# A change to a kernel

A Trainium2 kernel in raw Bass. Each change is traced through the code before it is run; then its result is given, and at the end why.

## The inputs

From the reference program:

~~~python
D_MODEL = 1024
BATCH = 1
SEQ = 512
DEPTH = 1
W_A = 512
A_GROUPS = 8
A_CONV = 3
W_B = 1024
LRU_HEADS = 8
LRU_HEAD_DIM = W_B // LRU_HEADS
B_CONV = 4
LRU_C = 8.0
W_C = 512
POOL_WINDOWS = (2, 4, 8, 16)
POOL_GROUPS = len(POOL_WINDOWS)
POOL_GROUP_DIM = W_C // POOL_GROUPS
N_BRANCH = 3
SPLITS = [W_A, 2 * W_A, 3 * W_A, 3 * W_A + W_B, 3 * W_A + 2 * W_B,
          3 * W_A + 2 * W_B + W_C, 3 * W_A + 2 * W_B + W_C + D_MODEL,
          3 * W_A + 2 * W_B + W_C + 2 * D_MODEL]
IN_COLS = 3 * W_A + 2 * W_B + W_C + N_BRANCH * D_MODEL
N_GROUPS = 4
EXPERTS_PER_GROUP = 4
N_EXPERTS = N_GROUPS * EXPERTS_PER_GROUP
TOP_K = 2
D_EXPERT = 512
EPS = 1e-6
kernel_name = "hybrid_conv_lru_pool_hmoe"
_drawn_inputs = setup_inputs
def setup_inputs(seed: int = 0) -> dict:
    key = jax.random.key(seed)
    ks = jax.random.split(key, 32)
    def nrm(k, shape, scale):
        return jax.random.normal(k, shape, jnp.float32) * scale
    L, D = DEPTH, D_MODEL
    u = jax.random.uniform(ks[12], (L, W_B), jnp.float32, minval=0.9, maxval=0.999)
    sig = u ** (1.0 / LRU_C)
    lam = jnp.log(sig) - jnp.log1p(-sig)
    return {
        "x": nrm(ks[0], (BATCH, SEQ, D), 1.0),
        "norm1_g": 1.0 + nrm(ks[1], (L, D), 0.02),
        "w_in": nrm(ks[2], (L, D, IN_COLS), D ** -0.5),
        "conv_a_w": nrm(ks[3], (L, A_CONV, W_A), A_CONV ** -0.5),
        "w_a_out": nrm(ks[4], (L, W_A, D), W_A ** -0.5),
        "conv_b_w": nrm(ks[5], (L, B_CONV, W_B), B_CONV ** -0.5),
        "conv_b_b": nrm(ks[6], (L, W_B), 0.01),
        "lru_wa": nrm(ks[7], (L, LRU_HEADS, LRU_HEAD_DIM, LRU_HEAD_DIM), LRU_HEAD_DIM ** -0.5),
        "lru_ba": nrm(ks[8], (L, LRU_HEADS, LRU_HEAD_DIM), 0.01),
        "lru_wx": nrm(ks[9], (L, LRU_HEADS, LRU_HEAD_DIM, LRU_HEAD_DIM), LRU_HEAD_DIM ** -0.5),
        "lru_bx": nrm(ks[10], (L, LRU_HEADS, LRU_HEAD_DIM), 0.01),
        "lru_lambda": lam,
        "w_b_out": nrm(ks[11], (L, W_B, D), W_B ** -0.5),
        "pool_w": nrm(ks[13], (L, POOL_GROUPS, POOL_GROUP_DIM, POOL_GROUP_DIM), POOL_GROUP_DIM ** -0.5),
        "pool_scale": 1.0 + nrm(ks[14], (L, W_C), 0.02),
        "w_c_out": nrm(ks[15], (L, W_C, D), W_C ** -0.5),
        "w_o": nrm(ks[16], (L, D, D), D ** -0.5),
        "norm2_g": 1.0 + nrm(ks[17], (L, D), 0.02),
        "router_grp_w": nrm(ks[18], (L, D, N_GROUPS), D ** -0.5),
        "router_grp_b": nrm(ks[19], (L, N_GROUPS), 0.01),
        "router_exp_w": nrm(ks[20], (L, D, N_EXPERTS), D ** -0.5),
        "router_exp_b": nrm(ks[21], (L, N_EXPERTS), 0.01),
        "moe_w1": nrm(ks[22], (L, N_EXPERTS, D, D_EXPERT), D ** -0.5),
        "moe_w3": nrm(ks[23], (L, N_EXPERTS, D, D_EXPERT), D ** -0.5),
        "moe_w2": nrm(ks[24], (L, N_EXPERTS, D_EXPERT, D), D_EXPERT ** -0.5),
        "final_g": 1.0 + nrm(ks[25], (D,), 0.02),
    }
def setup_inputs(seed=0):
    import zlib
    import numpy as np
    out = dict(_drawn_inputs(seed))
    spreads = {}
    factors = {'lru_ba': 64.0,
     'lru_bx': 64.0,
     'pool_scale': 10.815,
     'router_grp_b': 19.173,
     'router_exp_b': 35.441,
     'final_g': 7.87,
     'conv_b_b': 4.33,
     'norm2_g': 3.691}
    for name, (base, spread) in spreads.items():
        noise = np.random.default_rng([zlib.crc32(name.encode()), seed]).standard_normal(out[name].shape)
        drawn = base * np.exp(spread * noise) if base else spread * noise
        out[name] = __import__('jax').numpy.asarray(drawn.astype(out[name].dtype))
    for name, factor in factors.items():
        out[name] = (out[name] * factor).astype(out[name].dtype)
    return out
~~~

## The kernel

This version passes the check below. Parts that the changes do not touch are left out, as marked.

~~~python
from contextlib import ExitStack
import concourse.bass as bass
from concourse import mybir
P = 128
SEQ, D = 512, 1024
TT = SEQ // P
KD = D // P
NE, NG, EPG = 16, 4, 4
DE = 512
N = 512
RAW_SLOTS = 6
SUB_SLOTS = 4
EXTRAS = 7
SLOTS = (NE + EXTRAS) * P
# ... lines 15 to 22 left out
MUL, ADD, SUB = ALU.mult, ALU.add, ALU.subtract
# ... lines 24 to 32 left out
TITLES = []
# ... lines 34 to 36 left out
JOB = {t: i for i, t in enumerate(TITLES)}
SUBS, CHUNK_OF_JOB = [], []
# ... lines 39 to 44 left out
MIX_CHUNKS, MIX_SUBS = _c, len(SUBS)
SUBS_BEFORE = [sum(1 for s in SUBS if s[0] < j) for j in range(NJ + 1)]
assert MIX_SUBS == SUBS_BEFORE[NJ]
ROWS = {}
# ... lines 49 to 51 left out
    ROWS[_name] = _r
    _r += _n
NROWS = _r
def trunk(nc, x, norm1_g, w_in, conv_a_w, w_a_out, conv_b_w, conv_b_b, lru_wa, lru_ba, lru_wx,
# ... lines 56 to 58 left out
    out_rows = out.rearrange("b (t p) d -> (b t) p d", p=P)
# ... lines 60 to 66 left out
    y_dram = nc.dram_tensor("expert_rows", (SLOTS, D), F32, kind="Internal").ap()
    y_blocks = y_dram.rearrange("(b p) d -> b p d", p=P)
    with ExitStack() as ctx:
        def sb(name, shape, dt=F32):
# ... lines 71 to 73 left out
        ps = ctx.enter_context(nc.psum_tensor("ps", [P, 8, N], F32))
        raw = sb("raw", [P, RAW_SLOTS, 4, N])
        w_hi = sb("w_hi", [P, SUB_SLOTS, 2, N], F32R)
        w_lo = sb("w_lo", [P, SUB_SLOTS, 2, N], F32R)
        h_hi = sb("h_hi", [P, KD, SEQ], F32R)
        h_lo = sb("h_lo", [P, KD, SEQ], F32R)
# ... lines 80 to 82 left out
        sg = sb("sg", [P, 4, SEQ])
        ta = sb("ta", [P, 4, SEQ])
        tb = sb("tb", [P, 4, SEQ])
        tc = sb("tc", [P, 4, SEQ])
        td = sb("td", [P, 4, SEQ])
        ident = sb("ident", [P, P])
        rows = sb("rows", [NROWS, P])
# ... lines 90 to 92 left out
        stat = sb("stat", [P, 8, TT])
# ... lines 94 to 96 left out
        slot_iota = sb("slot_iota", [P, P])
        w_r = sb("w_r", [P, KD, 20])
        b_r = sb("b_r", [P, 20])
        rc = sb("rc", [P, 4, TT, NE])
        r1 = sb("r1", [P, 12, TT])
        routed16 = sb("routed16", [P, TT, NE], F16)
        cnt = sb("cnt", [P, 6, NE])
        pos_i = sb("pos_i", [P, 2, TT], I32)
        pos_rel = sb("pos_rel", [P, 2, TT])
        tick = sb("tick", [P, 1], F16)
        idx = sb("idx", [P, 1], I32)
# ... lines 108 to 110 left out
        m_rows = m[:, :].rearrange("p (t d) -> p t d", d=D)
        mt = m[:, :].rearrange("p (k s) -> p k s", s=SEQ)
        flat = {n: t[:, :, :].rearrange("p a b -> p (a b)") for n, t in (("ta", ta), ("tb", tb), ("tc", tc), ("td", td))}
        norm2_row, final_row = flat["tb"][:, 0:D], flat["tb"][:, D:2 * D]
        h2_nat = [flat["td"][:, 0:D], flat["td"][:, D:2 * D]]
        h2_t = [flat["tc"][:, i * D:(i + 1) * D].rearrange("p (k s) -> p k s", s=P) for i in range(2)]
        sel = flat["ta"][:, 0:D]
# ... lines 118 to 125 stand in the diff
        job_done = sem("job_done")
        act_read, dve_read = sem("act_read"), sem("dve_read")
        named = {}
        def s(name):
            if name not in named:
                named[name] = sem(name)
            return named[name]
# ... lines 133 to 138 left out
        def dve_reads(j):
            return sum(reader[k] in ("dve", "both") for k, _, _ in JOBS[:j + 1])
        def bank(j, q):
            return 4 * (j % 2) + q
        def col(name, i):
            r = ROWS[name] + i
            return cols[:, r:r + 1]
# ... lines 146 to 154 left out
        XTRA_BASE = (MIX_CHUNKS + 6 * NE, MIX_SUBS + 12 * NE)
        @block.sync
        def _(sp):
# ... lines 158 to 201 left out
            def body(e, last=False):
                c0 = MIX_CHUNKS + 4
                turn = e - 1
                if not last:
                    for i, w in enumerate((w1_c, w1_c, w3_c, w3_c)):
                        expert_chunk(c0 + i, turn, w[e, i % 2])
                for i in range(2):
                    expert_chunk(c0 + (i if last else 4 + i), turn, w2_c[e - 1, i])
# ... lines 210 to 212 left out
            sp.wait_ge(s("extras_known"), 1)
            n_extra = sp.value_load(xtra_i[0:1, 8:9], min_val=0, max_val=EXTRAS)
            with sp.If(n_extra > 0):
                with sp.Fori(0, EXTRAS) as j:
                    with sp.If(n_extra > j):
                        e = sp.value_load(xtra_i[0:1, bass.ds(j, 1)], min_val=0, max_val=NE - 1)
                        c0 = XTRA_BASE[0]
                        for i, w in enumerate((w1_c, w1_c, w3_c, w3_c, w2_c, w2_c)):
# ... lines 221 to 227 stand in the diff
        def _(pool):
            nc.gpsimd.memset(ident[:, :], 0.0).then_inc(s("pool_step"), 1)
# ... lines 230 to 241 stand in the diff
            pool.dma_start(b_r[:, NG:20], router_exp_b.partition_broadcast(P)).then_inc(s("router_in"), 16)
            nc.gpsimd.iota(slot_iota[:, :], pattern=[[1, P]], base=0, channel_multiplier=0,
# ... lines 244 to 260 left out
            nc.gpsimd.memset(ones16[:, :], 1.0).then_inc(s("pool_step"), 1)
            pool.wait_ge(s("pool_step"), 2)
# ... lines 263 to 268 stand in the diff
            for at in range(NE * P, SLOTS, SEQ):
                pool.wait_ge(s(f"filled{at}"), 16)
            pool.wait_ge(s("y_b1_scan"), 4)
            pool.dma_start(norm2_row, norm2_g.partition_broadcast(P)).then_inc(s("norm_rows"), 16)
            pool.dma_start(final_row, final_g.rearrange("(l d) -> l d", l=1).partition_broadcast(P)).then_inc(s("norm_rows"), 16)
            pool.wait_ge(s("m_split"), 2)
            pool.dma_start(m_rows, x_rows.rearrange("t p d -> p t d")).then_inc(s("x_again"), 16)
            for t in range(TT):
                pool.wait_ge(s("h2"), t + 1)
                pool.dma_start(h2_dram[t * P:(t + 1) * P, :], h2_nat[t % 2]).then_inc(s(f"h2_out{t}"), 16)
# ... lines 279 to 284 left out
            def gather(b, tick_no, first=False):
                pool.wait_ge(s("idx_made"), b + 1)
                if not first:
                    pool.wait_ge(s("sel_turned"), b)
                carry_waits(tick_no)
# ... lines 290 to 307 stand in the diff
            with pool.If(n_extra > 0):
                with pool.Fori(0, EXTRAS) as j:
                    with pool.If(n_extra > j):
                        gather(NE + j, 2 * (NE + j))
# ... lines 312 to 323 stand in the diff
            def hi_sub(dst_slot, src, cols_n):
                nc.scalar.activation(w_hi[:, dst_slot, 0:cols_n, :], src, ACT.Copy).then_inc(hi_made, 1)
            def split_next():
                i = made[0]
                j, c, half, _ = SUBS[i]
                if JOBS[j][0].startswith("lru"):
                    act.wait_ge(s(f"lru_in{JOBS[j][1]}"), 32)
                act.wait_ge(raw_in[c % RAW_SLOTS], 16 * (c // RAW_SLOTS + 1))
                if i >= SUB_SLOTS:
                    act.wait_ge(sub_used, i - SUB_SLOTS + 1)
                t, n = mix_sub(i)
                hi_sub(i % SUB_SLOTS, t, n)
                made[0] += 1
            def split_to(j):
                while made[0] < SUBS_BEFORE[min(j + 1, NJ)]:
                    split_next()
# ... lines 340 to 342 left out
            def moe_hi(i0, turn, c0, k):
                c = c0 + k // 2
# ... lines 345 to 365 stand in the diff
                for q in range(4):
                    act.wait_ge(s(name_in), q + 1)
                    nc.scalar.activation(y_hi[:, y0 + q, :], src[:, q, :], ACT.Copy).then_inc(s(name_out), 1)
            for j, (kind, arg, n) in enumerate(JOBS):
                title = TITLES[j]
                split_to(j + 1)
                if kind == "a_c":
                    wait_job(j)
                    for q in range(4):
                        ins = nc.scalar.activation(tb[:, q, :], ps[:, bank(j, q), :], ACT.Copy).then_inc(s("a_c"), 1)
# ... lines 376 to 454 left out
                elif kind in ("b_y0", "b_y1"):
# ... lines 456 to 458 left out
                    for q in range(4):
                        nc.scalar.activation(ta[:, q, :], ps[:, bank(j, q), :], ACT.Gelu_apprx_tanh).then_inc(s(f"gelu{g}"), 1)
# ... lines 461 to 464 left out
                elif kind == "b_out":
                    act.wait_ge(job_done, JOB["gate5"] + 1)
# ... lines 467 to 473 stand in the diff
                nc.scalar.activation(flat["ta"][:, 0:D], m_rows[:, t, :], ACT.Square,
# ... lines 475 to 480 stand in the diff
                b0 = bank(JOB["w_o0"], 2 * (t % 2))
# ... lines 482 to 488 stand in the diff
            nc.scalar.activation(r1[:, 6, :], r1[:, 5, :], ACT.Exp).then_inc(s("soft_exp"), 1)
            def sel_hi(b):
                act.wait_ge(s("sel_turned"), b + 1)
                nc.scalar.activation(h_hi[:, :, 0:P], ps[:, 4:6, :].rearrange("p a (k s) -> p (a k) s", s=P),
                                     ACT.Copy).then_inc(s("sel_hi"), 1)
# ... lines 494 to 497 left out
                nc.scalar.activation(silu, ps[:, 0, :], ACT.Silu).then_inc(s("silu"), 1)
            def hid_hi(b):
# ... lines 500 to 540 stand in the diff
                with act.Fori(0, EXTRAS) as j:
# ... lines 542 to 561 left out
        def _(dve):
# ... lines 563 to 565 left out
            def link(ins):
                steps[0] += 1
                ins.then_inc(s("dve_step"), 1)
                dve.wait_ge(s("dve_step"), steps[0])
            def lo_sub(slot, src, n):
                V.tensor_tensor(w_lo[:, slot, 0:n, :], src, w_hi[:, slot, 0:n, :], SUB).then_inc(lo_made, 1)
            def split_next():
                i = made[0]
                dve.wait_ge(hi_made, i + 1)
                t, n = mix_sub(i)
                lo_sub(i % SUB_SLOTS, t, n)
                made[0] += 1
            def split_to(j):
                while made[0] < SUBS_BEFORE[min(j + 1, NJ)]:
                    split_next()
            def more(j):
                if made[0] < SUBS_BEFORE[min(j + 3, NJ)]:
                    split_next()
            def moe_lo(i0, turn, c0, k):
# ... lines 585 to 607 stand in the diff
            link(V.tensor_scalar(z, e_, 2.0, None, ADD))
            link(V.reciprocal(z, z))
# ... lines 610 to 636 left out
                        V.tensor_scalar(td[:, q, :], tc[:, q, :], col("conv_a_w", 8 + q), None, MUL).then_inc(s("conv_a"), 1)
# ... lines 638 to 648 left out
                        V.tensor_tensor(ta[:, q, :], ps[:, bank(j, q), :], td[:, q, :], MUL).then_inc(s("y_a"), 1)
# ... lines 650 to 670 left out
                        V.scalar_tensor_tensor(out=y_lo[:, 4 + q, :], in0=ps[:, bank(j, q), :], scalar=col("pool_scale", q),
                                               in1=y_hi[:, 4 + q, :], op0=MUL, op1=SUB).then_inc(s("y_c_lo"), 1)
# ... lines 673 to 758 left out
            for t in range(TT):
                dve.wait_ge(s("w_o_tile"), t + 1)
                o = m_rows[:, t, N:D]
                V.tensor_tensor(o, o, ps[:, bank(j, t), :], ADD).then_inc(s("x_mid"), 1)
                dve.wait_ge(s("sq2"), t + 1)
                V.tensor_scalar(stat[:, 1, t:t + 1], stat[:, 0, t:t + 1], 1.0 / D, EPS, MUL, ADD).then_inc(s("ms2"), 1)
                dve.wait_ge(s("root2"), t + 1)
                link(V.reciprocal(stat[:, 3, t:t + 1], stat[:, 2, t:t + 1]))
                if t >= 2:
                    dve.wait_ge(s(f"h2_out{t - 2}"), 16)
# ... lines 769 to 781 stand in the diff
            link(V.tensor_reduce(r1[:, 0, :], lg, AX_X, ALU.max))
            link(V.tensor_tensor(rt[:, 6, :, 0:NG], lg, wide(r1[:, 0, :], NG), ALU.is_equal))
# ... lines 784 to 797 left out
            V.tensor_tensor(routed16[:, :, :], rt[:, 10, :, :], rt[:, 11, :, :], ADD).then_inc(s("routed"), 1)
            V.tensor_tensor(rt[:, 13, :, 0:NG], lg, wide(r1[:, 0, :], NG), SUB)
            V.tensor_tensor(r1[:, 5, :], r1[:, 3, :], r1[:, 2, :], SUB).then_inc(s("soft_in"), 1)
# ... lines 801 to 807 stand in the diff
            V.memset(cnt[:, 3, :], 1.0)
# ... lines 809 to 814 left out
            link(V.tensor_tensor(rt[:, 12, :, :], rt[:, 12, :, :], rc[:, 3, :, :], ADD))
            link(V.tensor_tensor(rt[:, 12, :, :], rt[:, 12, :, :], rank, ADD))
# ... lines 817 to 834 stand in the diff
                V.tensor_tensor(h_lo[:, :, 0:P], ps[:, 4:6, :].rearrange("p a (k s) -> p (a k) s", s=P),
                                h_hi[:, :, 0:P], SUB).then_inc(s("sel_lo"), 1)
# ... lines 837 to 842 left out
            def hid_lo(b):
# ... lines 844 to 864 stand in the diff
            V.tensor_copy(xtra_i[:, 8:9], cnt[0:1, 2, NE - 1:NE]).then_inc(s("extras_known"), 1)
            dve.wait_ge(s("soft_exp"), 2)
            link(V.tensor_reduce(r1[:, 7, :], rt[:, 14, :, 0:NG], AX_X, ADD))
            link(V.tensor_scalar(r1[:, 8, :], r1[:, 6, :], 1.0, None, ADD))
# ... lines 869 to 907 stand in the diff
                with dve.Fori(0, EXTRAS) as j:
# ... lines 909 to 916 stand in the diff
                        hid_of(b)
                        for k in range(8, 12):
                            moe_lo(ix, j, cx, k)
                        hid_lo(b)
                        y_half(b)
# ... lines 922 to 929 stand in the diff
                        ins.then_inc(s("merged"), 1)
                dve.wait_ge(s("sq3"), t + 1)
# ... lines 932 to 938 stand in the diff
            T = nc.tensor
            def three(o, a_hi, a_lo, b_hi, b_lo, start, stop):
                T.matmul(o, a_hi, b_hi, start=start, stop=False)
                T.matmul(o, a_hi, b_lo, start=False, stop=False)
                return T.matmul(o, a_lo, b_hi, start=False, stop=stop)
            pe.wait_ge(s("ident_made"), 1)
# ... lines 945 to 951 stand in the diff
                    ins = T.transpose(ps[:, k, t * P:(t + 1) * P], m_rows[:, t, k * P:(k + 1) * P], ident[:, :])
                    if t == TT - 1:
# ... lines 954 to 965 stand in the diff
                    if dve_reads(j - 2):
                        pe.wait_ge(dve_read, dve_reads(j - 2))
# ... lines 968 to 988 left out
                if kind == "w_o" and arg == 1:
                    for t in range(TT):
                        for i in range(4):
                            if t == 0:
                                sub_ready(sub[0] + i)
                            for k in range(2):
# ... lines 995 to 997 left out
                                ins = three(ps[:, bank(j, t), :], h_hi[:, kk, c], h_lo[:, kk, c],
                                            w_hi[:, slot, k, :], w_lo[:, slot, k, :], kk == 0, kk == KD - 1)
                            if t == TT - 1:
# ... lines 1001 to 1009 stand in the diff
                elif kind == "c_out":
                    pe.wait_ge(s("y_c_lo"), 4)
                elif kind == "b_out":
                    pe.wait_ge(s("y_b0_lo"), 4)
# ... lines 1014 to 1019 stand in the diff
                        pe.wait_ge(s("m_lo"), 2 * i + 2)
                    slot = sub[0] % SUB_SLOTS
                    for k in range(2):
                        kk = 2 * i + k
                        first, last = kk == 0, kk == 2 * n - 1
                        for q in range(4):
                            c = slice(q * P, (q + 1) * P)
                            if kind == "w_o":
                                ins = three(ps[:, bank(j, q), :], h_hi[:, kk, c], h_lo[:, kk, c],
                                            w_hi[:, slot, k, :], w_lo[:, slot, k, :], first, last)
                            else:
                                ins = three(ps[:, bank(j, q), :], w_hi[:, slot, k, c], w_lo[:, slot, k, c],
                                            rhs_hi[:, y0 + kk, :], rhs_lo[:, y0 + kk, :], first, last)
                    ins.then_inc(sub_used, 1)
# ... lines 1034 to 1055 stand in the diff
                o = ps[:, rb, t * NE:(t + 1) * NE]
                for u in range(min(t + 1, TT)):
                    ins = T.matmul(o, ltri[:, :] if u == t else ones16[:, :], routed16[:, u, :],
                                   start=(u == 0), stop=(u == min(t, TT - 1)))
            ins.then_inc(s("ranked"), 1)
            def idx_sum(b, first=False):
# ... lines 1062 to 1070 stand in the diff
                if not first:
                    pe.wait_ge(s("sel_lo"), b)
                for k in range(KD):
                    ins = T.transpose(ps[:, 4 + k // 4, (k % 4) * P:(k % 4 + 1) * P], sel[:, k * P:(k + 1) * P], ident[:, :])
                ins.then_inc(s("sel_turned"), 1)
            def turn_hid(b, first=False):
                pe.wait_ge(s("hid"), b + 1)
                if not first:
                    pe.wait_ge(s("hid_lo"), b)
# ... lines 1080 to 1113 left out
            def w2_of(b, i0, turn, k0, first=False):
                pe.wait_ge(s("hid_lo"), b + 1)
                if not first:
                    pe.wait_ge(s("y_act"), b)
                    pe.wait_ge(s("y_dve"), b)
# ... lines 1119 to 1142 stand in the diff
            n_extra = pe.value_load(xtra_i[0:1, 8:9], min_val=0, max_val=EXTRAS)
            with pe.If(n_extra > 0):
# ... lines 1145 to 1172 left out
~~~

## The check

Each version is built for the chip and then run in the instruction-level simulator with its race detector on. The run must end, and the outputs must be finite and agree with the reference within bounds. A version can fail by a data race, a semaphore race, a deadlock, NaN or inf, wrong values, a read of memory that it has not written, or a refusal by the build. The simulator fills memory that was never written with NaN and refuses most reads of bytes that still belong to an earlier tile.

## Change 1, to the kernel above

~~~diff
--- before.py
+++ after.py
@@ -118,8 +118,10 @@
         hid = flat["ta"][:, D:D + DE]
         silu = flat["ta"][:, D + DE:D + 2 * DE]
         y_out = flat["tc"][:, 0:D]
-        y_got = [[flat["ta"][:, 0:D], flat["ta"][:, D:2 * D]], [flat["td"][:, 0:D], flat["td"][:, D:2 * D]]]
+        y_last = flat["td"][:, 0:D]
+        y_got = [[raw[:, t, 2 * k:2 * k + 2, :].rearrange("p a b -> p (a b)") for k in range(2)] for t in range(TT)]
         rt = sg[:, 1:3, :].rearrange("p a (b t e) -> p (a b) t e", t=TT, e=NE)
+        logit = sg[:, 3, 0:20 * TT].rearrange("p (t e) -> p t e", e=20)
         slot_of = sg[:, 0, :].bitcast(F16).rearrange("p (a s) -> p a s", s=P)
         raw_in = [sem(f"raw_in{i}") for i in range(RAW_SLOTS)]
         hi_made, lo_made, sub_used = sem("hi_made"), sem("lo_made"), sem("sub_used")
@@ -221,7 +223,7 @@
                             expert_chunk(c0 + i, j, w[e, i % 2])
             for t in range(TT):
                 sp.wait_ge(s("final_rows"), t + 1)
-                sp.dma_start(out_rows[t], y_got[t % 2][0]).then_inc(s(f"stored{t}"), 16)
+                sp.dma_start(out_rows[t], y_got[t][0]).then_inc(s(f"stored{t}"), 16)
             for t in range(TT):
                 sp.wait_ge(s(f"stored{t}"), 16)
         @block.gpsimd
@@ -230,12 +232,6 @@
             pool.wait_ge(s("pool_step"), 1)
             nc.gpsimd.affine_select(out=ident[:, :], in_=ident[:, :], compare_op=ALU.not_equal, fill=1.0, base=0,
                                     pattern=[[-1, P]], channel_multiplier=1).then_inc(s("ident_made"), 1)
-            for name, w, k in (("norm1_g", norm1_g, 8), ("conv_a_w", conv_a_w, 12), ("conv_b_w", conv_b_w, 32),
-                               ("conv_b_b", conv_b_b, 8), ("lru_ba", lru_ba, 8), ("lru_bx", lru_bx, 8),
-                               ("lru_lambda", lru_lambda, 8), ("pool_scale", pool_scale, 4)):
-                src = w if len(w.shape) == 2 else w.rearrange("l a c -> l (a c)")
-                pool.dma_start(rows[ROWS[name]:ROWS[name] + k, :],
-                               src.rearrange("l (r c) -> (l r) c", c=P)).then_inc(s("rows_in"), 16)
             pool.dma_start(w_r[:, :, 0:NG], router_grp_w[0].rearrange("(k p) g -> p k g", p=P)).then_inc(s("router_in"), 16)
             pool.dma_start(w_r[:, :, NG:20], router_exp_w[0].rearrange("(k p) g -> p k g", p=P)).then_inc(s("router_in"), 16)
             pool.dma_start(b_r[:, 0:NG], router_grp_b.partition_broadcast(P)).then_inc(s("router_in"), 16)
@@ -263,6 +259,7 @@
             nc.gpsimd.affine_select(out=ltri[:, :], in_=ones16[:, :], compare_op=ALU.is_gt, fill=0.0, base=0,
                                     pattern=[[1, P]], channel_multiplier=-1).then_inc(s("iotas"), 1)
             flat_x = x.rearrange("b t d -> (b t) d")
+            pool.wait_ge(s("y_a"), 4)
             for at in range(NE * P, SLOTS, SEQ):
                 n_rows = min(SEQ, SLOTS - at)
                 pool.dma_start(y_dram[at:at + n_rows, :], flat_x[0:n_rows, :]).then_inc(s(f"filled{at}"), 16)
@@ -290,18 +287,20 @@
                 nc.gpsimd.indirect_dma_start(out=sel, out_offset=None, in_=h2_dram[:, :],
                                              in_offset=bass.IndirectOffsetOnAxis(ap=idx[:, 0:1], axis=0)
                                              ).then_inc(s("sel_in"), 16)
-            def store(b, tick_no):
+            def store(b, tick_no, rows_of=None):
                 pool.wait_ge(s("y_act"), b + 1)
                 pool.wait_ge(s("y_dve"), b + 1)
                 carry_waits(tick_no)
-                pool.dma_start(y_blocks[b], y_out).then_inc(s("y_stored"), 16)
+                pool.dma_start(y_blocks[b], y_out if rows_of is None else rows_of).then_inc(s("y_stored"), 16)
             gather(0, 0, first=True)
             gather(1, 1)
-            with pool.Fori(1, NE - 1) as e:
-                gather(e + 1, 2 * e)
-                store(e - 1, 2 * e + 1)
+            gather(2, 2)
+            with pool.Fori(1, NE - 2) as e:
+                gather(e + 2, 2 * e + 1)
+                store(e - 1, 2 * e + 2)
+            store(NE - 3, 2 * NE - 3)
             store(NE - 2, 2 * NE - 2)
-            store(NE - 1, 2 * NE - 1)
+            store(NE - 1, 2 * NE - 1, y_last)
             pool.wait_ge(s("y_stored"), 16 * NE)
             pool.wait_ge(s("extras_known"), 1)
             n_extra = pool.value_load(xtra_i[0:1, 8:9], min_val=0, max_val=EXTRAS)
@@ -312,12 +311,10 @@
                         store(NE + j, 2 * (NE + j) + 1)
                         pool.wait_ge(s("y_stored"), 16 * (NE + 1 + j))
             for t in range(TT):
-                if t >= 2:
-                    pool.wait_ge(s(f"stored{t - 2}"), 16)
                 for k in range(2):
-                    nc.gpsimd.indirect_dma_start(out=y_got[t % 2][k], out_offset=None, in_=y_dram[:, :],
+                    nc.gpsimd.indirect_dma_start(out=y_got[t][k], out_offset=None, in_=y_dram[:, :],
                                                  in_offset=bass.IndirectOffsetOnAxis(ap=pos_i[:, k, t:t + 1], axis=0)
-                                                 ).then_inc(s(f"y_got{t % 2}{k}"), 16)
+                                                 ).then_inc(s(f"y_got{t}{k}"), 16)
         @block.scalar
         def _(act):
             made = [0]
@@ -345,21 +342,33 @@
                 act.wait_ge(raw_in[c % RAW_SLOTS], 16 * (turn + c // RAW_SLOTS + 1))
                 act.wait_ge(sub_used, 12 * turn + (i0 + k - SUB_SLOTS + 1))
                 hi_sub((i0 + k) % SUB_SLOTS, raw[:, c % RAW_SLOTS, 2 * (k % 2):2 * (k % 2) + 2, :], 2)
-            for t in range(TT):
+            for name, w, k in (("norm1_g", norm1_g, 8), ("conv_a_w", conv_a_w, 12), ("conv_b_w", conv_b_w, 32),
+                               ("conv_b_b", conv_b_b, 8), ("lru_ba", lru_ba, 8), ("lru_bx", lru_bx, 8),
+                               ("lru_lambda", lru_lambda, 8), ("pool_scale", pool_scale, 4)):
+                src = w if len(w.shape) == 2 else w.rearrange("l a c -> l (a c)")
+                act.dma_start(rows[ROWS[name]:ROWS[name] + k, :],
+                               src.rearrange("l (r c) -> (l r) c", c=P)).then_inc(s("rows_in"), 16)
+            for t in (0, 2):
                 act.wait_ge(s(f"x_in{t}"), 16)
-                nc.scalar.activation(flat["ta" if t < 2 else "tb"][:, (t % 2) * D:(t % 2 + 1) * D], m_rows[:, t, :],
+                nc.scalar.activation(flat["ta"][:, t // 2 * D:(t // 2 + 1) * D], m_rows[:, t, :],
                                      ACT.Square, accum_out=stat[:, 0, t:t + 1]).then_inc(s("sq1"), 1)
             act.wait_ge(s("ms1"), 1)
             nc.scalar.activation(stat[:, 2, :], stat[:, 1, :], ACT.Sqrt).then_inc(s("root1"), 1)
+            act.wait_ge(s("rstd1"), 1)
+            for t in (1, 3):
+                nc.scalar.activation(m_rows[:, t, :], m_rows[:, t, :], ACT.Copy, scale=stat[:, 3, t:t + 1]).then_inc(s(f"x_scaled{t}"), 1)
+            split_next()
+            split_next()
+            for k in range(KD):
+                if k == 4 or k == 6:
+                    split_next()
+                act.wait_ge(s("x_turned"), k + 1)
+                nc.scalar.activation(h_hi[:, k, :], ps[:, k, :], ACT.Identity, scale=col("norm1_g", k)).then_inc(s("h_hi"), 1)
             act.wait_ge(s("cols_made"), 1)
             lam = cols[:, ROWS["lru_lambda"]:ROWS["lru_lambda"] + KD]
             nc.scalar.activation(c8[:, 0, :], lam, ACT.Abs).then_inc(s("abs_lam"), 1)
             act.wait_ge(s("abs_lam"), 1)
             nc.scalar.activation(c8[:, 1, :], c8[:, 0, :], ACT.Exp, scale=-1.0).then_inc(s("exp_lam"), 1)
-            split_to(0)
-            for k in range(KD):
-                act.wait_ge(s("x_turned"), k + 1)
-                nc.scalar.activation(h_hi[:, k, :], ps[:, k, :], ACT.Identity, scale=col("norm1_g", k)).then_inc(s("h_hi"), 1)
             def wait_job(j):
                 act.wait_ge(job_done, j + 1)
             def hi_of(src, name_in, name_out, y0, src_wait=None):
@@ -467,7 +476,7 @@
                     for q in range(4):
                         act.wait_ge(s("m_sum"), 4 * arg + q + 1)
                         nc.scalar.activation(h_hi[:, 4 * arg + q, :], mt[:, 4 * arg + q, :], ACT.Copy).then_inc(s("m_hi"), 1)
-            for t in range(TT):
+            def root_of(t):
                 act.wait_ge(s("x_mid"), t + 1)
                 if t:
                     act.wait_ge(s("sq2"), t)
@@ -475,6 +484,7 @@
                                      accum_out=stat[:, 0, t:t + 1]).then_inc(s("sq2"), 1)
                 act.wait_ge(s("ms2"), t + 1)
                 nc.scalar.activation(stat[:, 2, t:t + 1], stat[:, 1, t:t + 1], ACT.Sqrt).then_inc(s("root2"), 1)
+            def copy_h2_t(t):
                 act.wait_ge(s("h2_turned"), t + 1)
                 if t >= 2:
                     act.wait_ge(s("logits"), t - 1)
@@ -482,7 +492,17 @@
                 nc.scalar.activation(h2_t[t % 2].rearrange("p k s -> p (k s)"),
                                      ps[:, b0:b0 + 2, :].rearrange("p a b -> p (a b)"), ACT.Copy).then_inc(s("h2_t"), 1)
             c0, i0 = MIX_CHUNKS, MIX_SUBS
-            for k in range(4):
+            root_of(0)
+            root_of(1)
+            copy_h2_t(0)
+            root_of(2)
+            copy_h2_t(1)
+            root_of(3)
+            copy_h2_t(2)
+            for k in range(2):
+                moe_hi(i0, 0, c0, k)
+            copy_h2_t(3)
+            for k in range(2, 4):
                 moe_hi(i0, 0, c0, k)
             act.wait_ge(s("soft_in"), 1)
             nc.scalar.activation(rt[:, 14, :, 0:NG], rt[:, 13, :, 0:NG], ACT.Exp).then_inc(s("soft_exp"), 1)
@@ -500,41 +520,38 @@
                 act.wait_ge(s("hid_turned"), b + 1)
                 nc.scalar.activation(h_hi[:, 0:4, P:2 * P], ps[:, 6, :].rearrange("p (k s) -> p k s", s=P),
                                      ACT.Copy).then_inc(s("hid_hi"), 1)
-            def y_half(b, first=False):
+            def y_half(b, first=False, last=False):
                 act.wait_ge(s("y"), b + 1)
-                if not first:
+                if not first and not last:
                     act.wait_ge(s("y_stored"), 16 * b)
-                nc.scalar.activation(y_out[:, 0:N], ps[:, 2, :], ACT.Copy).then_inc(s("y_act"), 1)
+                nc.scalar.activation((y_last if last else y_out)[:, 0:N], ps[:, 2, :], ACT.Copy).then_inc(s("y_act"), 1)
             sel_hi(0)
             for k in range(4, 8):
                 moe_hi(i0, 0, c0, k)
             silu_of(0, first=True)
             sel_hi(1)
             c1, i1 = MIX_CHUNKS + 4, MIX_SUBS + 8
-            def body(e, first=False, last=False):
+            for k in range(4):
+                moe_hi(i1, 0, c1, k)
+            def body(e, turn_next=True, first=False):
                 turn = e - 1
-                for k in range(4):
-                    moe_hi(i1, turn, c1, k)
-                if last:
-                    hid_hi(e - 1)
-                    y_half(e - 1)
-                    return
                 for k in range(4, 8):
                     moe_hi(i1, turn, c1, k)
                 silu_of(e)
                 hid_hi(e - 1)
                 for k in range(8, 12):
                     moe_hi(i1, turn, c1, k)
-            body(1)
-            sel_hi(2)
-            y_half(0, first=True)
+                if turn_next:
+                    sel_hi(e + 1)
+                for k in range(4):
+                    moe_hi(i1, e, c1, k)
+                y_half(e - 1, first)
+            body(1, first=True)
             with act.Fori(2, NE - 1) as e:
                 body(e)
-                sel_hi(e + 1)
-                y_half(e - 1)
-            body(NE - 1)
-            y_half(NE - 2)
-            body(NE, last=True)
+            body(NE - 1, turn_next=False)
+            hid_hi(NE - 1)
+            y_half(NE - 1, last=True)
             act.wait_ge(s("extras_known"), 1)
             n_extra = act.value_load(xtra_i[0:1, 8:9], min_val=0, max_val=EXTRAS)
             with act.If(n_extra > 0):
@@ -585,23 +602,32 @@
                 dve.wait_ge(hi_made, 12 * turn + (i0 + k + 1))
                 c = c0 + k // 2
                 lo_sub((i0 + k) % SUB_SLOTS, raw[:, c % RAW_SLOTS, 2 * (k % 2):2 * (k % 2) + 2, :], 2)
+            for t in (1, 3):
+                dve.wait_ge(s(f"x_in{t}"), 16)
+                V.tensor_tensor_reduce(out=flat["tb"][:, t // 2 * D:(t // 2 + 1) * D], in0=m_rows[:, t, :], in1=m_rows[:, t, :],
+                                       scale=1.0, scalar=0.0, op0=MUL, op1=ADD,
+                                       accum_out=stat[:, 0, t:t + 1]).then_inc(s("sq1"), 1)
             dve.wait_ge(s("sq1"), TT)
             V.tensor_scalar(stat[:, 1, :], stat[:, 0, :], 1.0 / D, EPS, MUL, ADD).then_inc(s("ms1"), 1)
             dve.wait_ge(s("root1"), 1)
-            link(V.reciprocal(stat[:, 3, :], stat[:, 2, :]))
-            for t in range(TT):
-                V.tensor_scalar(m_rows[:, t, :], m_rows[:, t, :], stat[:, 3, t:t + 1], None, MUL).then_inc(s("x_scaled"), 1)
+            V.reciprocal(stat[:, 3, :], stat[:, 2, :]).then_inc(s("rstd1"), 1)
+            dve.wait_ge(s("rstd1"), 1)
+            for t in (0, 2):
+                V.tensor_scalar(m_rows[:, t, :], m_rows[:, t, :], stat[:, 3, t:t + 1], None, MUL).then_inc(s(f"x_scaled{t}"), 1)
             dve.wait_ge(s("rows_turned"), 1)
             V.tensor_copy(cols[:, :], ps[:, 7, 0:NROWS]).then_inc(s("cols_made"), 1)
+            split_next()
+            split_next()
+            for k in range(KD):
+                if k == 4 or k == 6:
+                    split_next()
+                dve.wait_ge(s("h_hi"), k + 1)
+                V.scalar_tensor_tensor(out=h_lo[:, k, :], in0=ps[:, k, :], scalar=col("norm1_g", k),
+                                       in1=h_hi[:, k, :], op0=MUL, op1=SUB).then_inc(s("h_lo"), 1)
             dve.wait_ge(s("iotas"), 10)
             for g, w in enumerate(WINDOWS):
                 link(V.tensor_scalar(inv_cnt[:, g, :], inv_cnt[:, g, :], float(w), None, ALU.min))
             link(V.reciprocal(inv_cnt[:, :, :], inv_cnt[:, :, :]))
-            split_to(0)
-            for k in range(KD):
-                dve.wait_ge(s("h_hi"), k + 1)
-                V.scalar_tensor_tensor(out=h_lo[:, k, :], in0=ps[:, k, :], scalar=col("norm1_g", k),
-                                       in1=h_hi[:, k, :], op0=MUL, op1=SUB).then_inc(s("h_lo"), 1)
             dve.wait_ge(s("exp_lam"), 1)
             lam = cols[:, ROWS["lru_lambda"]:ROWS["lru_lambda"] + KD]
             e_, z, z2, q_ = c8[:, 1, :], c8[:, 2, :], c8[:, 3, :], c8[:, 4, :]
@@ -769,13 +795,15 @@
                     dve.wait_ge(s("h2_turned"), t - 1)
                 V.scalar_tensor_tensor(out=h2_nat[t % 2], in0=m_rows[:, t, :], scalar=stat[:, 3, t:t + 1], in1=norm2_row,
                                        op0=MUL, op1=MUL).then_inc(s("h2"), 1)
+            c0, i0 = MIX_CHUNKS, MIX_SUBS
+            for k in range(2):
+                moe_lo(i0, 0, c0, k)
             dve.wait_ge(s("router_in"), 64)
-            lg, eg = rt[:, 4, :, 0:NG], rt[:, 5, :, :]
+            lg, eg = logit[:, :, 0:NG], logit[:, :, NG:20]
             for t in range(TT):
                 dve.wait_ge(s("logits"), t + 1)
-                pb = ps[:, bank(JOB["w_o1"], t), 0:20]
-                V.tensor_tensor(rt[:, 4, t, 0:NG], pb[:, 0:NG], b_r[:, 0:NG], ADD)
-                link(V.tensor_tensor(rt[:, 5, t, :], pb[:, NG:20], b_r[:, NG:20], ADD))
+                ins = V.tensor_tensor(logit[:, t, :], ps[:, bank(JOB["w_o1"], t), 0:20], b_r[:, :], ADD)
+            link(ins)
             e_no, grp_of, g_no = rc[:, 0, :, :], rc[:, 1, :, :], rc[:, 2, :, 0:NG]
             def wide(v, n):
                 return v.unsqueeze(2).to_broadcast([P, TT, n])
@@ -801,7 +829,15 @@
             dve.wait_ge(s("ranked"), 1)
             rb = bank(JOB["w_o0"], 0)
             rank, count = ps[:, rb, 0:TT * NE].rearrange("p (t e) -> p t e", e=NE), ps[:, rb, TT * NE:(TT + 1) * NE]
+            link(V.scalar_tensor_tensor(out=r1[:, 11, :], in0=rank[:, :, 0], scalar=1.0, in1=routed16[:, :, 0], op0=ADD, op1=MUL))
+            link(V.tensor_scalar(r1[:, 11, :], r1[:, 11, :], -1.0, None, ADD))
+            V.tensor_tensor(slot_of[:, 0:TT, :], slot_iota[:, :].unsqueeze(1).to_broadcast([P, TT, P]), wide(r1[:, 11, :], P),
+                            ALU.is_equal).then_inc(s("slots"), 1)
             link(V.tensor_scalar(cnt[:, 1, :], count, float(P), None, ALU.is_gt))
+            dve.wait_ge(s("idx_sum"), 1)
+            V.tensor_copy(idx[:, :], ps[:, 7, 0:1]).then_inc(s("idx_made"), 1)
+            for k in range(2, 4):
+                moe_lo(i0, 0, c0, k)
             for k in (2, 3):
                 link(V.scalar_tensor_tensor(out=cnt[:, 1, :], in0=count, scalar=float(k * P), in1=cnt[:, 1, :],
                                             op0=ALU.is_gt, op1=ADD))
@@ -817,18 +853,16 @@
             for k in range(2):
                 link(V.tensor_tensor(rt[:, 9, :, :], rt[:, 12, :, :], rt[:, 10 + k, :, :], MUL))
                 link(V.tensor_reduce(pos_rel[:, k, :], rt[:, 9, :, :], AX_X, ADD))
-            def slots(b, first=False):
-                if not first:
-                    dve.wait_ge(s("idx_sum"), b)
-                    V.tensor_scalar(pos_rel[:, :, :], pos_rel[:, :, :], -float(P), None, ADD).then_inc(s("pos_moved"), 1)
-                    dve.wait_ge(s("pos_moved"), b)
+            def slots(b):
+                dve.wait_ge(s("idx_sum"), b)
+                V.tensor_scalar(pos_rel[:, :, :], pos_rel[:, :, :], -float(P), None, ADD).then_inc(s("pos_moved"), 1)
+                dve.wait_ge(s("pos_moved"), b)
                 V.tensor_tensor(slot_of, slot_iota[:, :].unsqueeze(1).to_broadcast([P, 2 * TT, P]),
                                 pos_rel[:, :, :].rearrange("p k t -> p (k t)").unsqueeze(2).to_broadcast([P, 2 * TT, P]),
                                 ALU.is_equal).then_inc(s("slots"), 1)
-            def idx_of(b, first=False):
+            def idx_of(b):
                 dve.wait_ge(s("idx_sum"), b + 1)
-                if not first:
-                    dve.wait_ge(s("sel_in"), 16 * b)
+                dve.wait_ge(s("sel_in"), 16 * b)
                 V.tensor_copy(idx[:, :], ps[:, 7, 0:1]).then_inc(s("idx_made"), 1)
             def sel_lo(b):
                 dve.wait_ge(s("sel_hi"), b + 1)
@@ -844,21 +878,15 @@
                 dve.wait_ge(s("hid_hi"), b + 1)
                 V.tensor_tensor(h_lo[:, 0:4, P:2 * P], ps[:, 6, :].rearrange("p (k s) -> p k s", s=P),
                                 h_hi[:, 0:4, P:2 * P], SUB).then_inc(s("hid_lo"), 1)
-            def y_half(b, first=False):
+            def y_half(b, first=False, last=False):
                 dve.wait_ge(s("y"), b + 1)
-                if not first:
+                if not first and not last:
                     dve.wait_ge(s("y_stored"), 16 * b)
-                V.tensor_copy(y_out[:, N:D], ps[:, 3, :]).then_inc(s("y_dve"), 1)
+                V.tensor_copy((y_last if last else y_out)[:, N:D], ps[:, 3, :]).then_inc(s("y_dve"), 1)
             link(V.tensor_copy(pos_i[:, :, :], pos_rel[:, :, :]))
-            slots(0, first=True)
-            idx_of(0, first=True)
             slots(1)
+            sel_lo(0)
             idx_of(1)
-            slots(2)
-            c0, i0 = MIX_CHUNKS, MIX_SUBS
-            for k in range(4):
-                moe_lo(i0, 0, c0, k)
-            sel_lo(0)
             link(V.tensor_tensor(xtra[:, :, :], cnt[0:1, 2, :].unsqueeze(1).to_broadcast([1, 8, NE]), xtra[:, :, :], ALU.is_le))
             link(V.tensor_reduce(xtra_n[:, :], xtra[:, :, :], AX_X, ADD))
             link(V.tensor_copy(xtra_i[:, 0:8], xtra_n[:, :]))
@@ -869,39 +897,39 @@
             link(V.tensor_tensor(r1[:, 8, :], r1[:, 8, :], r1[:, 7, :], MUL))
             link(V.reciprocal(r1[:, 9, :], r1[:, 8, :]))
             link(V.tensor_tensor(r1[:, 10, :], r1[:, 9, :], r1[:, 6, :], MUL))
+            c1, i1 = MIX_CHUNKS + 4, MIX_SUBS + 8
             for k in range(4, 8):
                 moe_lo(i0, 0, c0, k)
+            slots(2)
             hid_of(0, first=True)
             sel_lo(1)
-            c1, i1 = MIX_CHUNKS + 4, MIX_SUBS + 8
-            def body(e, last=False, ahead=True):
+            for k in range(4):
+                moe_lo(i1, 0, c1, k)
+            idx_of(2)
+            def body(e, ahead=True, turn_next=True, first=False):
                 turn = e - 1
-                if ahead:
-                    idx_of(e + 1)
-                for k in range(4):
-                    moe_lo(i1, turn, c1, k)
-                if last:
-                    hid_lo(e - 1)
-                    y_half(e - 1)
-                    return
                 for k in range(4, 8):
                     moe_lo(i1, turn, c1, k)
                 hid_lo(e - 1)
+                if ahead:
+                    slots(e + 2)
                 for k in range(8, 12):
                     moe_lo(i1, turn, c1, k)
                 hid_of(e)
-            body(1)
-            sel_lo(2)
-            slots(3)
-            y_half(0, first=True)
-            with dve.Fori(2, NE - 1) as e:
+                if turn_next:
+                    sel_lo(e + 1)
+                for k in range(4):
+                    moe_lo(i1, e, c1, k)
+                if ahead:
+                    idx_of(e + 2)
+                y_half(e - 1, first)
+            body(1, first=True)
+            with dve.Fori(2, NE - 2) as e:
                 body(e)
-                sel_lo(e + 1)
-                slots(e + 2)
-                y_half(e - 1)
-            body(NE - 1, ahead=False)
-            y_half(NE - 2)
-            body(NE, last=True, ahead=False)
+            body(NE - 2, ahead=False)
+            body(NE - 1, ahead=False, turn_next=False)
+            hid_lo(NE - 1)
+            y_half(NE - 1, last=True)
             dve.wait_ge(s("extras_known"), 1)
             n_extra = dve.value_load(xtra_i[0:1, 8:9], min_val=0, max_val=EXTRAS)
             with dve.If(n_extra > 0):
@@ -909,8 +937,8 @@
                     with dve.If(n_extra > j):
                         b = NE + j
                         cx, ix = XTRA_BASE
+                        slots(b)
                         idx_of(b)
-                        slots(b + 1)
                         sel_lo(b)
                         for k in range(8):
                             moe_lo(ix, j, cx, k)
@@ -922,8 +950,8 @@
             for t in range(TT):
                 o = m_rows[:, t, :]
                 for k in range(2):
-                    dve.wait_ge(s(f"y_got{t % 2}{k}"), 16 * (t // 2 + 1))
-                    ins = V.scalar_tensor_tensor(out=o, in0=y_got[t % 2][k], scalar=r1[:, 9 + k, t:t + 1], in1=o, op0=MUL, op1=ADD)
+                    dve.wait_ge(s(f"y_got{t}{k}"), 16)
+                    ins = V.scalar_tensor_tensor(out=o, in0=y_got[t][k], scalar=r1[:, 9 + k, t:t + 1], in1=o, op0=MUL, op1=ADD)
                     if k == 0:
                         link(ins)
                     else:
@@ -932,7 +960,7 @@
                 V.tensor_scalar(stat[:, 5, t:t + 1], stat[:, 4, t:t + 1], 1.0 / D, EPS, MUL, ADD).then_inc(s("ms3"), 1)
                 dve.wait_ge(s("root3"), t + 1)
                 link(V.reciprocal(stat[:, 7, t:t + 1], stat[:, 6, t:t + 1]))
-                V.scalar_tensor_tensor(out=y_got[t % 2][0], in0=o, scalar=stat[:, 7, t:t + 1], in1=final_row,
+                V.scalar_tensor_tensor(out=y_got[t][0], in0=o, scalar=stat[:, 7, t:t + 1], in1=final_row,
                                        op0=MUL, op1=MUL).then_inc(s("final_rows"), 1)
         @block.tensor
         def _(pe):
@@ -945,7 +973,7 @@
             pe.wait_ge(s("rows_in"), 8 * 16)
             T.transpose(ps[:, 7, 0:NROWS], rows[:, :], ident[0:NROWS, 0:NROWS]).then_inc(s("rows_turned"), 1)
             for t in range(TT):
-                pe.wait_ge(s("x_scaled"), t + 1)
+                pe.wait_ge(s(f"x_scaled{t}"), 1)
                 for k in range(KD):
                     if t == 0 and k == 7:
                         pe.wait_ge(s("cols_made"), 1)
@@ -954,12 +982,29 @@
                         ins.then_inc(s("x_turned"), 1)
             def sub_ready(i):
                 pe.wait_ge(lo_made, i + 1)
+            def turn_h2(t):
+                pe.wait_ge(s("h2"), t + 1)
+                if t == 0:
+                    pe.wait_ge(dve_read, dve_reads(JOB["w_o0"]))
+                if t >= 2:
+                    pe.wait_ge(s("h2_t"), t - 1)
+                for k in range(KD):
+                    ins = T.transpose(ps[:, bank(JOB["w_o0"], 2 * (t % 2) + k // 4), (k % 4) * P:(k % 4 + 1) * P],
+                                      h2_nat[t % 2][:, k * P:(k + 1) * P], ident[:, :])
+                ins.then_inc(s("h2_turned"), 1)
+            def route(t):
+                if t == 0:
+                    pe.wait_ge(s("router_in"), 64)
+                pe.wait_ge(s("h2_t"), t + 1)
+                pe.wait_ge(s("x_mid"), t + 1)
+                for k in range(KD):
+                    ins = T.matmul(ps[:, bank(JOB["w_o1"], t), 0:20], h2_t[t % 2][:, k, :], w_r[:, k, :],
+                                   start=(k == 0), stop=(k == KD - 1))
+                ins.then_inc(s("logits"), 1)
             sub = [0]
             for j, (kind, arg, n) in enumerate(JOBS):
                 if j < 2:
                     pe.wait_ge(s("h_lo"), 4 * j + 4)
-                    if j == 0:
-                        pe.wait_ge(s("h_lo"), KD)
                 else:
                     if act_reads(j - 2):
                         pe.wait_ge(act_read, act_reads(j - 2))
@@ -1001,9 +1046,19 @@
                                 ins.then_inc(sub_used, 1)
                         if t < TT - 1:
                             ins.then_inc(s("w_o_tile"), 1)
+                        if t == 1:
+                            turn_h2(0)
+                        elif t == 2:
+                            route(0)
+                            turn_h2(1)
                     pe.wait_ge(sub_used, sub[0] + 4)
                     pe.sem_inc(s("w_o_tile"), 1)
                     sub[0] += 4
+                    route(1)
+                    turn_h2(2)
+                    route(2)
+                    turn_h2(3)
+                    route(3)
                     continue
                 if kind == "a_out":
                     pe.wait_ge(s("y_a_lo"), 4)
@@ -1014,6 +1069,8 @@
                 rhs_hi, rhs_lo, y0 = (y_hi, y_lo, 4 if kind == "c_out" else 0) if "_out" in kind else (h_hi, h_lo, 0)
                 for i in range(n):
                     sub_ready(sub[0])
+                    if j == 0 and i > 1:
+                        pe.wait_ge(s("h_lo"), 2 * i + 2)
                     if kind == "b_out" and i == 2:
                         pe.wait_ge(s("y_b1_lo"), 4)
                     if kind == "w_o":
@@ -1034,22 +1091,6 @@
                     sub[0] += 1
                 pe.wait_ge(sub_used, sub[0])
                 pe.sem_inc(job_done, 1)
-            pe.wait_ge(s("router_in"), 64)
-            pe.wait_ge(dve_read, dve_reads(JOB["w_o0"]))
-            for t in range(TT):
-                pe.wait_ge(s("h2"), t + 1)
-                if t >= 2:
-                    pe.wait_ge(s("h2_t"), t - 1)
-                for k in range(KD):
-                    ins = T.transpose(ps[:, bank(JOB["w_o0"], 2 * (t % 2) + k // 4), (k % 4) * P:(k % 4 + 1) * P],
-                                      h2_nat[t % 2][:, k * P:(k + 1) * P], ident[:, :])
-                ins.then_inc(s("h2_turned"), 1)
-                pe.wait_ge(s("h2_t"), t + 1)
-                pe.wait_ge(s("x_mid"), t + 1)
-                for k in range(KD):
-                    ins = T.matmul(ps[:, bank(JOB["w_o1"], t), 0:20], h2_t[t % 2][:, k, :], w_r[:, k, :],
-                                   start=(k == 0), stop=(k == KD - 1))
-                ins.then_inc(s("logits"), 1)
             pe.wait_ge(s("routed"), 1)
             rb = bank(JOB["w_o0"], 0)
             for t in range(TT + 1):
@@ -1062,9 +1103,10 @@
                 pe.wait_ge(s("slots"), b + 1)
                 if not first:
                     pe.wait_ge(s("idx_made"), b)
-                for a in range(2 * TT):
+                n = TT if first else 2 * TT
+                for a in range(n):
                     ins = T.matmul(ps[:, 7, 0:1], slot_of[:, a, :], tok_id[:, a % TT:a % TT + 1],
-                                   start=(a == 0), stop=(a == 2 * TT - 1))
+                                   start=(a == 0), stop=(a == n - 1))
                 ins.then_inc(s("idx_sum"), 1)
             def turn_sel(b, first=False):
                 pe.wait_ge(s("sel_in"), 16 * (b + 1))
@@ -1119,24 +1161,26 @@
                 down(b, i0, turn, k0)
             i0, i1 = MIX_SUBS, MIX_SUBS + 8
             idx_sum(0, first=True)
+            turn_sel(0, first=True)
             idx_sum(1)
-            turn_sel(0, first=True)
             w1_of(0, i0, 0, first=True)
             w3_of(0, i0, 0, first=True)
             turn_sel(1)
-            def body(e, first=False, ahead=True):
-                if ahead:
-                    idx_sum(e + 1)
+            idx_sum(2)
+            def body(e, first=False, ahead=True, turn_next=True):
                 w1_of(e, i1, e - 1)
                 turn_hid(e - 1, first)
                 w3_of(e, i1, e - 1)
+                if turn_next:
+                    turn_sel(e + 1)
                 if ahead:
-                    turn_sel(e + 1)
+                    idx_sum(e + 2)
                 w2_of(e - 1, i1, e - 1, 8, first)
             body(1, first=True)
-            with pe.Fori(2, NE - 1) as e:
+            with pe.Fori(2, NE - 2) as e:
                 body(e)
-            body(NE - 1, ahead=False)
+            body(NE - 2, ahead=False)
+            body(NE - 1, ahead=False, turn_next=False)
             turn_hid(NE - 1)
             w2_of(NE - 1, i1, NE - 1, 0)
             pe.wait_ge(s("extras_known"), 1)
~~~

### Trace

1. Diff in order.
- Views: `y_last` = td[:,0:D]. `y_got[t][k]` moves to raw slots 0..3. `logit` = sg[:,3,0:80].
- SP stores from `y_got[t][0]`. The `rows` DMAs move from Pool to ACT. Pool waits `y_a` 4 before the fills.
- Pool loop: three gathers ahead, ticks renumbered, last store from `y_last`. Final gathers get one semaphore each.
- ACT/DVE start: squares and scaling split by t (`sq1`, `rstd1`, `x_scaled{t}`); h_hi/h_lo interleaved with sub splits.
- ACT: `root_of`, `copy_h2_t`, a new expert body. DVE: one logit add, an early block-0 slot list in r1[:,11], `idx_made` issued early, new bodies.
- PE: `turn_h2`/`route` inside w_o1, finer `h_lo` waits, idx_sum(0) over TT terms, `turn_sel(0)` before idx_sum(1), new bodies.

2. Row loads: row counts are 8+12+32+8+8+8+8+4 = 88, in eight DMAs, and PE waits `8 * 16`. That is the full total, so no partial completion can satisfy it.

3. Start. ACT adds 2 to `sq1` and DVE adds 2; DVE waits 4, the sum of all. The DVE squares land in tb and ACT's in ta, so they are disjoint. The reciprocal increments `rstd1`; ACT waits for it before scaling rows 1 and 3 in place, and DVE before rows 0 and 2. DVE's own reads of rows 1 and 3 finished before `sq1` reached 4. PE has one `x_scaled{t}` per t. The new ACT Copy takes a [P,1] scale, an ordinary ACTIVATE operand; the Trainium skill (ScalarE activation tables) says scale may be a per-partition pointer.

4. Does ACT read `col("norm1_g", k)` before cols exists, since `cols_made` is now waited later? `x_turned` is incremented only at t == 3, and PE passed `pe.wait_ge(s("cols_made"), 1)` at t == 0, k == 7. Closed by that line; DVE inherits it through `h_hi`.

5. Job 0 uses banks 0..3. `h_lo` 4 means both engines have read banks 0..3. Sub i=2 waits 6 for kk 4,5; i=3 waits 8 for kk 6,7. Job 1 waits 8 before banks 4..7. Both engines make subs 2 and 3 at k = 4 and 6, so there is no cycle.

6. w_o1. After tile 1, `turn_h2(0)` waits `h2` 1 and the reads of w_o0. `h2` 1 needs `w_o_tile` 1, already given. `route(0)` waits `x_mid` 1 before overwriting bank(w_o1, 0). ACT runs root 0, root 1, copy 0, root 2, copy 1, root 3, copy 2. DVE's `h2` for t=2 needs `h2_turned` 1, given after tile 1. No cycle appears. ACT's two early hi subs pair with DVE's two early lo subs.

7. Block-0 values: r1[:,11] = (rank+1)*routed - 1, which is rank where routed and -1 elsewhere. `affine_select` with is_gt gives an exclusive rank, so slots 0..127 match the first block of expert 0. slot_of is 8 x 128 fp16 in sg[:,0]; the first half is written and `n = TT` reads that half. Each op has only one PSUM tensor input (`rank`).

8. What else was held by the old, late `idx_made` 1? Formerly slots(0) and idx_of(0) ran after the whole count and rank computation. Now DVE issues, in order:
- `link(V.tensor_scalar(cnt[:, 1, :], count, float(P), ...))`;
- wait `idx_sum` 1, then copy idx with `idx_made` 1;
- moe_lo for k = 2, 3;
- for k in (2, 3), ops with `in0=count`;
- later `link(V.tensor_tensor(rt[:, 12, :, :], rt[:, 12, :, :], rank, ADD))`.
`count` and `rank` are PSUM views: `rb = bank(JOB["w_o0"], 0)`, with rank in columns 0..63 and count in 64..79. Several reads of that bank therefore follow `idx_made` 1.

9. Who writes PSUM after `idx_made` 1? Pool's gather(0) waits `idx_made` 1 and skips `sel_turned`; its DMA gives `sel_in` 16. PE's `turn_sel(0, first=True)` waits `sel_in` 16, skips `sel_lo`, and writes `ps[:, 4 + k // 4, ...]`, banks 4 and 5, over the full 512 columns. It now precedes idx_sum(1), so it does not even wait for `slots` 2. The `carry_waits` body is left out.

10. Is rb bank 4 or bank 0? `bank(j, q)` = 4*(j%2)+q. The job table is left out, but shapes give its parity. A job makes 4 blocks of 128 features.
- Input projection: A 1536 columns = 3 jobs, B 2048 = 4, C 512 = 1, gates 3072 = 6 (`gate5` is the last).
- lru: two matrices for 8 heads in groups of four = 4. Pool: 1, with `pool_scale` over q.
- Outputs: a, b and c at 1024 features = 2 each, 6 in all. w_o = 2.
The sum is 27. The odd terms are A's 3, C's 1 and pool's 1; an alternative even grouping of lru keeps it odd. With w_o last, w_o1 is job 26 on banks 0..3 and w_o0 is job 25 on banks 4..7. So rb = 4.

11. By hand: PE ranks into bank 4, DVE reads count once and copies idx. Pool gathers and signals, and PE transposes sel into bank 4. DVE meanwhile does two lo subs, then reads count and rank in bank 4. No semaphore goes from these DVE reads to PE: `slots` 1 and `idx_made` 1 both precede them, and `sel_lo` is skipped for the first block. Moreover sel_lo(0) on DVE comes after them, so nothing there holds PE back. The Trainium skill (PSUM) says a TensorE write and a VectorE read in one bank and quadrant must be guarded, since the hardware does not arbitrate. If the transposes land first, rank and count become activation data.

12. Would another parity close it? With rb = 0 the next writer would be w1_of(0), whose waits are left out, and turn_sel(0) would hit only consumed logit banks. The verdict therefore leans on the count in step 10.

13. Remaining places. Pool ticks: gathers 0,1,2, loop e=1 gives 3 and 4, e=13 gives 27 and 28, then 29, 30, 31; extras start at 32. Consistent. idx_of(b) waits `sel_in` 16*b before overwriting idx. `y_last` overlays h2_nat[0], whose write-out has to precede the gathers (the lines of that wait are left out). The final gathers write raw after `y_stored` 16*NE, which follows all sub reads. DVE slots(e+2) waits `idx_sum` e+2, given in the previous PE body. No second fault was met.

14. Weighing: the early `idx_made` lets PE overwrite bank 4 while DVE still has count and rank to read. The missing order exists on every schedule; wrong values would follow only on some. The forecast is a data race in PSUM, with the unseen job table as the remaining doubt.

Verdict before the run: it fails with a data race (chance of passing: 14 in 100).

### Result

The version failed with a data race.

~~~text
PsumBankConflict: PSUM bank conflict (core 0): PE WRITE(ps) and the earlier DVE READ(ps) both use PSUM bank 4, partitions 0-31, and nothing orders them: the earlier instruction is DVE instruction #392 and engine PE is only synchronized with DVE instructions through #382.
Prior Instruction I-2210 : DVE TensorScalarPtr wait:S[dve_step]>=95 out=[dt.float32@sg_set+1280:[[2048, 128], [1, 64]]] in=[dt.float32@ps_set+2048:[[4096, 128], [1, 64]], 128] op0=AluOpType.is_ge reverse0=False op1=AluOpType.bypass reverse1=False apply_transpose=False is_tensor_scalar_addr=False is_scalar_tensor_tensor=False is_tensor_tensor_scan=False negate_second_output=False  update:S[dve_step]++1
Current Instruction I-4954 :  PE Matmult wait:S[sel_in]>=16 out=[dt.float32@ps_set+2048:[[4096, 128], [1, 128]]] in=[dt.float32@ident_set:[[128, 128], [1, 128]], dt.float32@ta_set:[[2048, 128], [1, 128]]] start_tensor_calc=True stop_tensor_calc=True is_transpose=True tile_size=(128, 128) tile_position=(0, 0) 
~~~

## Trying a fix

Steps 8 to 11 found it. DVE #392 reads ps_set+2048, 64 columns: `rank` in bank 4. It writes sg_set+1280, which is `rt[:, 12]`, in a line likely left out before the printed adds. The PE transpose after `sel_in` 16 knows DVE only through #382. PE must wait for the last `rank` read.

~~~diff
--- before.py
+++ after.py
@@ -850,5 +850,6 @@
             link(V.tensor_tensor(rt[:, 12, :, :], rt[:, 12, :, :], cnt[:, 5, :].unsqueeze(1).to_broadcast([P, TT, NE]), MUL))
             link(V.tensor_tensor(rt[:, 12, :, :], rt[:, 12, :, :], rc[:, 3, :, :], ADD))
-            link(V.tensor_tensor(rt[:, 12, :, :], rt[:, 12, :, :], rank, ADD))
+            V.tensor_tensor(rt[:, 12, :, :], rt[:, 12, :, :], rank, ADD).then_inc(s("rank_read"), 1)
+            dve.wait_ge(s("rank_read"), 1)
             for k in range(2):
                 link(V.tensor_tensor(rt[:, 9, :, :], rt[:, 12, :, :], rt[:, 10 + k, :, :], MUL))
@@ -1162,4 +1163,5 @@
             i0, i1 = MIX_SUBS, MIX_SUBS + 8
             idx_sum(0, first=True)
+            pe.wait_ge(s("rank_read"), 1)
             turn_sel(0, first=True)
             idx_sum(1)
~~~

The add of `rank` is the last printed read of bank 4 before the transposes, so its completion orders them after every count and rank read. DVE reaches it needing only `idx_sum` 1 and early subs, which PE and ACT have already supplied, so no cycle arises. The early gather stays. The risks are one more semaphore and a second fault behind the first, perhaps in left-out extras, square or chunk lines. A pass is likely. Chance of passing: 85 in 100.

The patched version passed the check.

The run confirms that the `rank_read` wait orders PE after the DVE reads and that no second fault appears; the patched version was not run on a chip. The patch cures the fault. It keeps the early gather, but gives up the overlap of the first transposes with the DVE rank work up to the add. The `is_ge` line was guessed to lie before the printed adds.

## Why change 1 failed

The deciding rule, in the message and the Trainium skill (PSUM), is that accesses of one bank and quadrant by two engines need ordering. Before the change, `idx_of(0, first=True)` stood after all the `rank` and `count` reads, so the chain from `idx_made` 1 through the gather to `turn_sel(0, first=True)` ordered them.

A chip is exposed too: coinciding accesses raise an error and give wrong data, and an early transpose overwrites ranks.

The trace in hindsight. Steps 8 to 11 decided it. Step 10's job count rested on a left-out table; recounted, 3+4+1+6+4+1+6+2 = 27, and the message confirms bank 4, which also settles step 12. The reported DVE read is a left-out line that step 8's list lacks, though it lies in the same window.

Step 13 is false in "after `y_stored` 16*NE, which follows all sub reads": extra blocks also read raw subs later, and there `pool.wait_ge(s("y_stored"), 16 * (NE + 1 + j))` precedes the final gathers. Its claim about the h2_dram write-out rested on left-out lines.

To carry over. When a signal is moved earlier to start a DMA sooner, follow it to each PSUM access it releases, and list every access of the same bank and quadrant that another engine still issues after the signal. Each of them has to be ordered with the released access, as the one `rank_read` wait on the last read does here for all of them.
